# A change to a kernel

A Trainium2 kernel in raw Bass. Each change is traced through the code before it is run; then its result is given, and at the end why.

## The inputs

From the reference program:

~~~python
D_MODEL = 1024
BATCH = 1
SEQ = 256
DEPTH = 2
DEC_BATCH = 8
DEC_SEQ = 1
PAST_LEN = 1024
PAGE_SIZE = 128
N_AB = (DEPTH + 1) // 2
N_C = DEPTH // 2
H_A = 8
DH_A = 64
MOBA_BLOCK = 256
MOBA_TOPK = 3
MOBA_Q_BLOCK = 16
H_B = 8
DK_B = 64
DV_B = 64
RET_CHUNK = 128
H_C = 8
DH_C = D_MODEL // H_C
MLSTM_CHUNK = 128
D_FF = 11 * D_MODEL // 4
CONV_W = 3
ROPE_THETA = 10000.0
EPS = 1e-6
W_A = H_A * DH_A
W_B = H_B * DV_B
W_C = H_C * DH_C
IN_AB = 3 * W_A + 2 * H_B * DK_B + 2 * W_B
IN_C = 4 * W_C + 2 * H_C
AB_SPLITS = (W_A, 2 * W_A, 3 * W_A, 3 * W_A + H_B * DK_B, 3 * W_A + 2 * H_B * DK_B, 3 * W_A + 2 * H_B * DK_B + W_B)
C_SPLITS = (W_C, 2 * W_C, 3 * W_C, 4 * W_C, 4 * W_C + H_C)
F32 = jnp.float32
kernel_name = "moba_retnet_mlstm_convffn_step"
~~~

The reference program's inputs, by name, type and shape:

~~~text
x_prompt: float32 [1, 256, 1024]
x_sample: float32 [8, 1, 1024]
cache_k: float32 [1, 80, 128, 8, 64]
cache_v: float32 [1, 80, 128, 8, 64]
page_table: int32 [8, 8]
state_ret: float32 [1, 8, 8, 64, 64]
state_mlstm_C: float32 [1, 8, 8, 128, 128]
state_mlstm_n: float32 [1, 8, 8, 128]
state_mlstm_m: float32 [1, 8, 8]
state_ffn_conv: float32 [2, 8, 2, 2816]
ab_norm_g: float32 [1, 1024]
ab_w_in: float32 [1, 1024, 3584]
ab_ret_norm_g: float32 [1, 512]
ab_w_out: float32 [1, 1024, 1024]
c_norm_g: float32 [1, 1024]
c_w_in: float32 [1, 1024, 4112]
c_gate_bias: float32 [1, 2, 8]
c_out_norm_g: float32 [1, 1024]
c_w_out: float32 [1, 1024, 1024]
ffn_norm_g: float32 [2, 1024]
ffn_w1: float32 [2, 1024, 2816]
ffn_w3: float32 [2, 1024, 2816]
ffn_conv_w: float32 [2, 3, 2816]
ffn_conv_b: float32 [2, 2816]
ffn_w2: float32 [2, 2816, 1024]
final_norm_g: float32 [1024]
~~~

## The kernel

This version passes the check below. Parts that the changes do not touch are left out, as marked.

~~~python
from contextlib import ExitStack
import concourse.bass as bass
import numpy as np
from concourse import mybir
F32 = mybir.dt.float32
F32R = mybir.dt.float32r
I32 = mybir.dt.int32
ALU = mybir.AluOpType
ACT = mybir.ActivationFunctionType
AX = mybir.AxisListType.X
P = 128
D = 1024
KT = D // P
TP = 256
NB = 8
T = TP + NB
# ... lines 17 to 19 left out
H = 8
DA = 64
# ... lines 22 to 26 left out
EPS = 1e-6
# ... lines 28 to 31 left out
RING = 4
# ... lines 33 to 35 left out
C_ID, C_PERM, C_BONES = 0, 128, 256
C_COS, C_SIN = 384, 384 + T
C_AMASK = C_SIN + T
C_RDIFF = C_AMASK + 384
C_MMASK = C_RDIFF + 384
C_RDEC = C_MMASK + 384
C_GAM = C_RDEC + 16
C_QSEL = C_GAM + 4
# ... lines 44 to 59 stand in the diff
ROPED = list(range(0, 8)) + list(range(12, 20))
JOBS1 = [(n, t, half) for n, t in (("q", 2), ("k", 2), ("v", 2), ("k", 0), ("k", 1), ("v", 0), ("v", 1)) for half in (0, 1)]
CRING = 3
EXP_MAX = 41.0
def jobs_until(u):
    return sum(len(v) for k, v in JOBS_AFTER.items() if k <= u)
# ... lines 66 to 92 left out
def build(nc, consts, x_prompt, x_sample, cache_k, cache_v, page_table, state_ret, state_mlstm_C, state_mlstm_n,
# ... lines 94 to 97 left out
    with ExitStack() as ctx:
        sems = {}
        def sem(name):
            if name not in sems:
                sems[name] = ctx.enter_context(nc.semaphore(name))
            return sems[name]
# ... lines 104 to 111 left out
        raw = [sbuf(ctx, f"w_raw{i}", [P, 8, 256]) for i in range(RING)]
        with ExitStack() as st:
            w_pairs = [sbuf(st, f"v_far{i}", [P, 2, 512]) for i in range(2 * RING)]
        whi = [sbuf(ctx, f"w_hi{i}", [P, 8, P], F32R) for i in range(RING)]
        wlo = [sbuf(ctx, f"w_lo{i}", [P, 8, P], F32R) for i in range(RING)]
# ... lines 117 to 123 left out
        actA = [sbuf(ctx, "actA_hi", [P, KT, T], F32R), sbuf(ctx, "actA_lo", [P, KT, T], F32R)]
        cst = sbuf(ctx, "cst", [P, NCONST])
# ... lines 126 to 131 left out
        rstd = sbuf(ctx, "rstd", [P, T])
        var = sbuf(ctx, "var", [P, T])
        nwt = sbuf(ctx, "nwt", [P, T])
        bank = [ctx.enter_context(nc.psum_tensor(f"bank{i}", [P, 512], F32)) for i in range(8)]
        with ExitStack() as st:
            z0 = sbuf(st, "z0", [P, 28, T])
            tok = {n: sbuf(st, f"tok_{n}", [P, 2, 512]) for n in ("ka", "va", "kb", "vb")}
            tks = {n: sbuf(st, f"tks_{n}", [NB, 512]) for n in ("qa", "ka", "va", "kb", "vb")}
            kv = [sbuf(st, f"kv{i}", [P, 2, 512]) for i in range(4)]
            with ExitStack() as su:
                head_pairs = [sbuf(su, f"v_head{i}", [P, 2, 512]) for i in range(2)]
            smx = [sbuf(st, f"smx{i}", [P, 384]) for i in range(2)]
# ... lines 144 to 148 left out
            s0 = sbuf(st, "s0", [P, 4, NB, DA])
            sm = sbuf(st, "sm", [P, 80])
            pts = sbuf(st, "pts", [P, NPAGE, 64])
            rst = sbuf(st, "rst", [64, 512])
            dgs = sbuf(st, "dgs", [NB, NB, H])
            dgp = sbuf(st, "dgp", [NB, NB, H])
            pg = sbuf(st, "pg", [1, NB * NPAGE], I32)
        zf = z0[:, :, :].rearrange("p a b -> p (a b)")
        kdec = zf[:, 4 * T:4 * T + 1024].rearrange("p (t n) -> p t n", t=2)
        ovv = tok["kb"]
        prd = rst[0:NB, :]
        sqf = sq[:, :, :].rearrange("p a b -> p (a b)")
        prow = [zf[0:32, 8 * T:8 * T + PAST], sqf[0:32, 0:PAST]]
        vdg = [sqf[0:NB, 1024 + 512 * i:1536 + 512 * i].rearrange("p (b e) -> p b e", b=NB) for i in range(2)]
# ... lines 163 to 189 left out
        def as_pair(two_pages):
            return two_pages.rearrange("p (t n) -> p t n", t=2)
# ... lines 192 to 199 stand in the diff
            return 4 + (4 * b + n) % 3
        y_rows = [raw[i][:, 0:4, :].rearrange("p a b -> p (a b)") for i in range(3)]
        x_tok = zf[:, 0:2048].rearrange("p (t n) -> p t n", t=2)
# ... lines 203 to 207 left out
        perm = cst[:, C_PERM:C_PERM + P]
        bones = cst[:, C_BONES:C_BONES + P]
        cos = cst[:, C_COS:C_COS + T]
        sin = cst[:, C_SIN:C_SIN + T]
        eye8 = cst[0:NB, C_ID:C_ID + NB]
        def zt(n, c, a=0, b=T):
            return z0[:, TILE0[n] + c, a:b]
        U_IN0, U_OUT0, U_UP0, U_DN0, U_IN1, U_OUT1, U_UP1, U_DN1, U_END = np.cumsum(
            [0, 28, 8, 44, 32, 34, 8, 44, 32]).tolist()
        E_IN0, E_OUT0, E_UP0, E_DN0, E_IN1, E_OUT1, E_UP1, E_DN1, E_END = np.cumsum(
# ... lines 218 to 224 stand in the diff
            if U_OUT1 <= u < U_OUT1 + 8:
                return u // 2 + (2 if u < U_OUT1 + 4 else -2)
# ... lines 227 to 235 left out
        w_out0 = ab_w_out[0].rearrange("(k p) n -> p k n", p=P)
# ... lines 237 to 243 left out
        def _(sp):
            def load_raw(r, src, i8=0):
                if r >= RING:
                    sp.wait_ge(sem("lo_ready"), 2 * (r - RING) + 2 + i8)
                sp.dma_start(raw[r % RING][:, 0:src.shape[1], :], src).then_inc(sem(f"w_landed{r % RING}"), 16)
# ... lines 249 to 255 left out
                    sp.wait_ge(sem("k_reduced"), j - KRING + 1)
# ... lines 257 to 261 left out
            def v_pair(n, s, *freed):
# ... lines 263 to 277 left out
            loaded = 0
# ... lines 279 to 281 left out
            sp.dma_start(cst[:, C_PERM:NCONST], consts[:, C_PERM:NCONST]).then_inc(sem("const_landed"), 16)
            for n in range(1, 14):
                load_raw(n, w_in0[:, :, 256 * n:256 * n + 256])
                if n == 4:
                    sp.wait_ge(sem("pages_landed"), 16)
# ... lines 287 to 325 stand in the diff
            for b in range(NB):
                sp.dma_start(ret_sample[0, b].rearrange("(c q) d e -> (q d) c e", q=2), s0[:, :, b, :]).then_inc(sem("s0_landed"), 16)
# ... lines 328 to 342 left out
            sp.wait_ge(sem("lo_ready"), U_IN1 - 2 * RING + 2)
# ... lines 344 to 369 left out
            sp.wait_ge(sem("lo_ready"), U_OUT1 + 8)
# ... lines 371 to 383 left out
        def _(pool):
# ... lines 385 to 406 left out
            def split_lo(u):
                pool.wait_ge(sem("hi_ready"), u + 1)
                if u == LOOK:
                    pool.wait_ge(sem("lo_ready"), LOOK)
                G.tensor_tensor(wlo[u % RING][:], raw[u // 2 % RING][:, :, first_col(u):first_col(u) + P],
                                whi[u % RING][:].bitcast(F32), ALU.subtract).then_inc(sem("lo_ready"), 1)
            def rope_cos(u):
                r = ROPED.index(u)
                pool.wait_ge(sem("evac"), u + 1)
# ... lines 416 to 422 left out
                pool.wait_ge(sem("sin_prod"), r + 1)
                pool.wait_ge(sem("cos_prod"), r + 1)
                G.tensor_tensor(z0[:, u, :], smx[r % 2][:, 0:T], rmk[r % 2][:, 0:T], ALU.add).then_inc(sem("roped"), 1)
            for u in range(28):
                if u + LOOK < 28:
                    split_lo(u + LOOK)
                if u == 2:
                    pool.wait_ge(sem("ss_done"), 1)
                    G.memset(q2[:].bitcast(F32), 0.0).then_inc(sem("pool_set"), 1)
                if u - 1 in ROPED:
# ... lines 433 to 444 stand in the diff
                                tks["vb"][:, DA * h:DA * h + DA].unsqueeze(1).to_broadcast([NB, NB, DA]),
                                ALU.mult).then_inc(sem("v_diag"), 1)
            pool.wait_ge(sem("gate_act"), 1)
# ... lines 448 to 453 stand in the diff
                for s in range(4):
                    G.memset(ffa[s][:, 0:2], 0.0).then_inc(sem("pool_set"), 1)
# ... lines 456 to 475 left out
            pool.wait_ge(sem("lo_ready"), U_IN1 + 30)
# ... lines 477 to 479 left out
            pool.wait_ge(sem("jobs_out"), len(JOBS) + 6)
# ... lines 481 to 501 left out
            pool.wait_ge(sem("gate_act"), 2)
# ... lines 503 to 506 left out
                    pool.wait_ge(sem("gate_act"), a - 27)
                G.tensor_tensor(z1[:, a:b, :], z1[:, a:b, :], z1[:, a - 8:b - 8, :], ALU.mult).then_inc(sem("mix_gated"), 1)
            for h in range(1, H, 2):
                pool.wait_ge(sem("mix_hi"), H // 2 + h + 2)
                pool.wait_ge(sem("mix_lo"), 5 + h)
                G.tensor_tensor(actA[1][:, h, :], z1[:, 8 + h, :], actA[0][:, h, :].bitcast(F32), ALU.subtract).then_inc(sem("mix_lo"), 1)
            ffn_pool(1, 3)
        @block.scalar
        def _(act):
# ... lines 516 to 531 left out
                    act.wait_ge(sem("mm_done"), u - RING + 1 + i8)
                nk = row_tiles(u)[1]
                A(whi[u % RING][:, 0:nk, :], raw[pair_of(u) % RING][:, 0:nk, first_col(u):first_col(u) + P], ACT.Copy
                  ).then_inc(sem("hi_ready"), 1)
# ... lines 536 to 541 left out
            def rsqrt_seed(name, n, src, tmp, dst):
                act.preload_act_table_set("natural_log_exp_and_others")
                act.wait_ge(sem(f"{name}_var"), n)
                A(tmp, src, ACT.Ln).then_inc(sem("ln_done"), 1)
                lns[0] += 1
                act.wait_ge(sem("ln_done"), lns[0])
                A(dst, tmp, ACT.Exp, scale=-0.5).then_inc(sem(f"{name}_seed"), 1)
# ... lines 549 to 580 left out
                    A(dst, bank[5 + n % 2][0:dst.shape[0], :], ACT.Copy, scale=scale).then_inc(sem("jobs_out"), 1)
            def samp_rows(g, t):
                act.wait_ge(sem("samp_st"), 2 * g + t + 1)
                A(prow[g][:, 512 * t:512 * t + 512], bank[4][0:32, :], ACT.Copy).then_inc(sem("samp_rows"), 1)
            def samp_exp(g):
                act.wait_ge(sem("samp_bias"), g + 1)
                for n in range(NBLK):
                    blk = prow[g][:, MOBA_BLOCK * n:MOBA_BLOCK * n + MOBA_BLOCK]
                    A(blk, blk, ACT.Exp, bias=sm[0:32, 24 + n:25 + n],
                      accum_out=sm[0:32, 32 + n:33 + n]).then_inc(sem("samp_exp"), 1)
                A(sm[0:32, 36:37], sm[0:32, 68:69], ACT.Exp, bias=sm[0:32, 28:29]).then_inc(sem("samp_exp"), 1)
            def samp_pt_out(g):
                act.wait_ge(sem("samp_pt"), g + 1)
                A(pts[:, :, 32 * g:32 * g + 32], bank[4][:, 256:512].rearrange("p (a b) -> p a b", a=NPAGE), ACT.Copy
                  ).then_inc(sem("samp_pt_out"), 1)
            def evac(u):
                act.wait_ge(sem("mm_done"), u + 1)
                A(z0[:, u, :], bank[in0_bank(u)][:, 0:T], ACT.Copy, scale=DA ** -0.5 if u < 4 or 16 <= u < 20 else 1.0
                  ).then_inc(sem("evac"), 1)
            for u in range(U_LATE):
# ... lines 601 to 604 left out
                if u == 0:
# ... lines 606 to 611 left out
                    for l in range(2):
                        act.wait_ge(sem("param_t"), 4 + l)
                        A(convb[l][:].rearrange("p b j f -> p (b j f)"), bank[5 + l][:, 0:352], ACT.Copy).then_inc(sem("param_out"), 1)
                    A(pick3[:], cst[0:64, C_HMASK:C_HMASK + 8], ACT.Copy).then_inc(sem("param_out"), 1)
# ... lines 616 to 623 stand in the diff
                act.dma_start(os_[0].rearrange("b o h d -> (b o) (h d)"), tks[n][:]).then_inc(sem("stored"), 16)
            n_stored += 4
# ... lines 626 to 639 left out
                    act.wait_ge(sem("attn_pv"), h - 1)
                A(ptt[h % 2][:], bank[6][:, 0:384], ACT.Copy).then_inc(sem("attn_pt_out"), 1)
            def attn_out(c):
                act.wait_ge(sem("attn_pv"), 2 * c + 2)
                A(actA[0][:, c, 0:TP], bank[0][:, 0:TP], ACT.Copy).then_inc(sem("attn_hi"), 1)
            def ret_mask(h):
                if h >= 2:
                    act.wait_ge(sem("ret_pv"), h - 1)
                A(rmk[h % 2][:], cst[:, C_RDIFF:C_RDIFF + 384], ACT.Exp, scale=LOG_G[h]).then_inc(sem("ret_mask"), 1)
# ... lines 649 to 716 stand in the diff
                    if n < 7:
                        split_hi(u0 + n + LOOK + 1)
# ... lines 719 to 759 left out
                        act.dma_start(o.rearrange("t (f p) -> t f p", p=P), rows).then_inc(sem("stored"), 16)
# ... lines 761 to 779 left out
            act.wait_ge(sem("stored"), 16 * n_stored)
            act.wait_ge(sem("s0_landed"), 32 * NB)
# ... lines 782 to 807 left out
            act.dma_start(m_prompt[0, 0].rearrange("(h o) -> h o", o=1), g8[:, 2:3]).then_inc(sem("stored"), 16)
# ... lines 809 to 814 left out
                A(dst, bank[4 + n % 4][0:dst.shape[0], :], ACT.Copy).then_inc(sem("jobs_out"), 1)
# ... lines 816 to 823 left out
                    act.wait_ge(sem("jobs_out"), len(JOBS) + 2)
                    A(q3[0:NB, :], ts1["q"][:], ACT.Copy).then_inc(sem("rows_hi"), 1)
                if j == 4:
                    act.wait_ge(sem("jobs_out"), len(JOBS) + 4)
# ... lines 828 to 837 left out
            act.dma_start(m_sample[0], s8[:, 11, :]).then_inc(sem("stored"), 16)
# ... lines 839 to 842 left out
                    act.wait_ge(sem("rows_lo"), 4)
# ... lines 844 to 850 left out
                A(z1[:, h, 0:TP], b[:, 0:TP], ACT.Square).then_inc(sem("head_sq"), 1)
# ... lines 852 to 866 left out
                        A(z1[:, 24:30, :], z1[:, 24:30, :], ACT.Sigmoid).then_inc(sem("gate_act"), 1)
# ... lines 868 to 874 left out
            A(z1[:, 0:8, TP:T], z1[:, 16:24, TP:T], ACT.Square).then_inc(sem("head_sq"), 1)
# ... lines 876 to 878 left out
                A(z1[:, c, :], z1[:, c, :], ACT.Sigmoid).then_inc(sem("gate_act"), 1)
            act.wait_ge(sem("head_out"), 3 * H)
            act.wait_ge(sem("mm_done"), U_OUT1)
            for h in range(H):
                act.wait_ge(sem("ret_mix"), H // 2 + h + 1)
                A(actA[0][:, h, :], z1[:, 8 + h, :], ACT.Copy).then_inc(sem("mix_hi"), 1)
                if h == 2:
                    act.dma_start(C_prompt[0, 0].rearrange("h e d -> e h d"), tk1["k"][:, 0, :].rearrange("p (h d) -> p h d", h=H)
                                  ).then_inc(sem("stored"), 16)
# ... lines 888 to 895 left out
                    act.dma_start(n_prompt[0, 0], R_A[:, 0:DC]).then_inc(sem("stored"), 16)
# ... lines 897 to 899 left out
            act.wait_ge(sem("stored"), 16 * n_stored)
# ... lines 901 to 911 left out
            act.wait_ge(sem("stored"), 16 * n_stored)
            act.wait_ge(sem("row_stored"), 32)
        @block.vector
        def _(dve):
# ... lines 916 to 921 left out
            def split_lo(u, i8=0):
                if u >= U_END:
                    return
                dve.wait_ge(sem("hi_ready"), u + 1 + i8)
                nk = row_tiles(u)[1]
                V.tensor_tensor(wlo[u % RING][:, 0:nk, :], raw[pair_of(u) % RING][:, 0:nk, first_col(u):first_col(u) + P],
                                whi[u % RING][:, 0:nk, :].bitcast(F32), ALU.subtract).then_inc(sem("lo_ready"), 1)
# ... lines 929 to 955 left out
            for rot in (cos, sin):
                step(V.tensor_tensor(rot, rot, rstd[:], ALU.mult))
            def rope_sin(u):
                r = ROPED.index(u)
# ... lines 960 to 966 stand in the diff
                    dve.wait_ge(sem("q_b"), b + 1)
                    dve.wait_ge(sem(f"kv_landed{j % KRING}"), 32 * (j // KRING + 1))
                    V.tensor_tensor(kv[j % KRING][:], kv[j % KRING][:], bank[QUERY_BANK[b]][:, :].unsqueeze(1).to_broadcast([P, 2, 512]),
# ... lines 970 to 973 left out
                                    kv[(j - 1) % KRING][:].rearrange("p t (h d) -> p t h d", h=H), AX, ALU.add).then_inc(sem("k_reduced"), 1)
            def own_scores():
                dve.wait_ge(sem("jobs_out"), JOBS.index(("t", "ka", 2)) + 1)
                step(V.tensor_tensor(prd, tks["qa"][:], tks["ka"][:], ALU.mult))
# ... lines 978 to 980 left out
            def samp_choose(g):
                dve.wait_ge(sem("samp_rows"), 2 * g + 2)
# ... lines 983 to 1002 left out
            def samp_norm(g):
                dve.wait_ge(sem("samp_exp"), 5 * g + 5)
                step(V.tensor_reduce(sm[0:32, 37:38], sm[0:32, 32:37], AX, ALU.add))
                step(V.reciprocal(sm[0:32, 38:39], sm[0:32, 37:38]))
                V.tensor_scalar(sm[0:32, 39:40], sm[0:32, 36:37], sm[0:32, 38:39], None, ALU.mult).then_inc(sem("samp_p"), 1)
                V.tensor_scalar(prow[g], prow[g], sm[0:32, 38:39], None, ALU.mult).then_inc(sem("samp_p"), 1)
            def own_weights(g):
                dve.wait_ge(sem("own_s"), g + 2)
                V.tensor_tensor(dgp[:, 4 * g:4 * g + 4, :], bank[4][0:NB, 0:32].rearrange("p (b h) -> p b h", b=4),
                                eye8[:, 4 * g:4 * g + 4].unsqueeze(2).to_broadcast([NB, 4, H]), ALU.mult).then_inc(sem("own_diag"), 1)
            for u in range(U_LATE):
                if u - 1 in ROPED:
                    rope_sin(u - 1)
# ... lines 1016 to 1033 stand in the diff
                V.tensor_reduce(sm[:, 5 + 2 * s:6 + 2 * s], smx[s][:, 128:384], AX, ALU.max, negate=True).then_inc(sem("attn_nmax"), 1)
            def attn_norm(h):
# ... lines 1036 to 1040 left out
            def attn_lo(c):
                dve.wait_ge(sem("attn_hi"), c + 1)
                V.tensor_tensor(actA[1][:, c, 0:TP], bank[0][:, 0:TP], actA[0][:, c, 0:TP].bitcast(F32),
                                ALU.subtract).then_inc(sem("attn_lo"), 1)
            def ret_weights(h):
# ... lines 1046 to 1069 stand in the diff
            for t in range(2):
# ... lines 1071 to 1093 stand in the diff
            for c in range(4):
                V.scalar_tensor_tensor(z0[:, c, :], z0[:, 24 + c, :], gains[:, G_RET + c:G_RET + c + 1], z0[:, 20 + c, :],
                                       ALU.mult, ALU.mult).then_inc(sem("ret_mix"), 1)
            for c in range(4):
# ... lines 1098 to 1113 stand in the diff
                                ALU.add).then_inc(sem("x_ready"), 1)
            def out_proj(stage, u0, e0, g, dst):
                for n in range(8):
                    split_lo(u0 + n + LOOK)
                    dve.wait_ge(sem("mm_done"), u0 + n + 1)
# ... lines 1119 to 1132 left out
                    dve.wait_ge(sem("mm_done"), u + 1 + i8)
# ... lines 1134 to 1177 left out
                            dve.wait_ge(sem("mm_done"), u_dn + 8 * c + j + 1)
# ... lines 1179 to 1190 left out
                dve.wait_ge(sem("mm_done"), U_IN1 + t + 1)
# ... lines 1192 to 1199 left out
                V.tensor_tensor(dst, ts1[name][:], src.bitcast(F32), ALU.subtract).then_inc(sem("rows_lo"), 1)
            def in1(e, c, scale, i8=0):
                dve.wait_ge(sem("mm_done"), U_IN1 + e + 1 + i8)
# ... lines 1203 to 1311 left out
                dve.wait_ge(sem("mix_hi"), H // 2 + h + 2)
                if h:
                    dve.wait_ge(sem("mix_lo"), 5 + h)
                V.tensor_tensor(actA[1][:, h, :], z1[:, 8 + h, :], actA[0][:, h, :].bitcast(F32), ALU.subtract).then_inc(sem("mix_lo"), 1)
# ... lines 1316 to 1345 left out
        def _(pe):
# ... lines 1347 to 1349 left out
            def claim(b, name, value):
                if b in last_reader:
                    pe.wait_ge(*last_reader[b])
                last_reader[b] = (sem(name), value)
# ... lines 1354 to 1396 left out
            def query(b):
                claim(QUERY_BANK[b], "k_mult", 4 * b + 4)
                if b == 0:
                    pe.wait_ge(sem("rows_lo"), 1)
                    pe.wait_ge(sem("param_out"), 7)
                M(bank[QUERY_BANK[b]][:, :], pick3[:, b:b + 1].to_broadcast([64, P]), q2[:], start=True, stop=True).then_inc(sem("q_b"), 1)
            def samp_st(g, t):
                pe.wait_ge(sem("k_reduced"), 16 * g + 16)
                claim(4, "samp_rows", 2 * g + t + 1)
                for q in range(4):
                    ins = TR(bank[4][0:32, P * q:P * q + P],
                             sc_all[:, 4 * t + q, 4 * g:4 * g + 4, :].rearrange("p b h -> p (b h)"), ident)
                ins.then_inc(sem("samp_st"), 1)
            def own_column():
                claim(4, "own_diag", 2)
                pe.wait_ge(sem("own_diag"), 1)
                for g in range(2):
# ... lines 1414 to 1433 stand in the diff
            def v_round(n):
                g, i = n // 4, n % 4
                pe.wait_ge(sem("samp_pt_out"), g + 1)
                pe.wait_ge(sem(f"v_landed{n}"), 128)
                for t in range(2):
                    for s in range(4):
                        b, page = 4 * g + s, 2 * i + t
                        ins = M(v_out(g, s), pts[:, page, 8 * b:8 * b + 8], v_home[n][s][:, t, :], start=False, stop=page == NPAGE - 1)
                        if t:
                            ins.then_inc(sem("v_used"), 1)
            def in0_unit(u):
                claim(in0_bank(u), "evac", u + 1)
                unit(u, in0_bank(u), actA, ready=("norm_lo", 0) if u == 0 else None)
            for u in range(U_LATE):
                in0_unit(u)
                if u == 0:
# ... lines 1450 to 1458 left out
                    for l in range(2):
                        claim(5 + l, "param_out", 5 + l)
                        for q in range(4):
                            ins = TR(bank[5 + l][:, 88 * q:88 * q + 88], cb_rows[l][:, q, :], ident[0:88, 0:88])
# ... lines 1463 to 1471 stand in the diff
                    for t in range(2):
                        M(bank[6][:, t:t + 1], rstd[0:1, P * t:P * t + P], ones[0:1, 0:1], start=True, stop=True)
                    M(bank[6][0:NB, 2:3], rstd[0:1, TP:T], ones[0:1, 0:1], start=True, stop=True).then_inc(sem("param_t"), 1)
                for n in range(jobs_until(u - 1), jobs_until(u)):
# ... lines 1476 to 1489 stand in the diff
                for t in range(3):
                    ins = TR(bank[6][:, P * t:P * t + P], smx[h % 2][:, P * t:P * t + P], ident)
# ... lines 1492 to 1496 left out
            def attn_pv(h):
                c, r = h // 2, 64 * (h % 2)
                if h % 2 == 0:
                    claim(0, "attn_lo", c + 1)
                pe.wait_ge(sem("attn_pt_out"), h + 1)
                v = tok["va"]
                causal_pv(bank[0][r:r + 64, :], v[:, 0, DA * h:DA * h + DA], v[:, 1, DA * h:DA * h + DA], ptt[h % 2]
                          ).then_inc(sem("attn_pv"), 1)
# ... lines 1505 to 1510 left out
            def ret_pv(h):
# ... lines 1512 to 1514 left out
                pe.wait_ge(sem("ret_masked"), h + 1)
                v = tok["vb"]
# ... lines 1517 to 1608 stand in the diff
                for n in range(8):
                    b = (e0 + n) % RING
# ... lines 1611 to 1839 left out
~~~

## The check

Each version is built for the chip and then run in the instruction-level simulator with its race detector on. The run must end, and the outputs must be finite and agree with the reference within bounds. A version can fail by a data race, a semaphore race, a deadlock, NaN or inf, wrong values, a read of memory that it has not written, or a refusal by the build. The simulator fills memory that was never written with NaN and refuses most reads of bytes that still belong to an earlier tile.

## Change 1, to the kernel above

~~~diff
--- before.py
+++ after.py
@@ -44,16 +44,18 @@
 C_HMASK = C_QSEL + 4
 NCONST = C_HMASK + 8
 G_AB, G_RET, G_C, G_OUT, G_FFN, G_FIN = 0, 8, 12, 20, 28, 44
-JOBS_AFTER = {5: [("t", "qa", 2)], 10: [("t", "ka", 0), ("t", "ka", 1), ("t", "ka", 2)],
-              13: [("t", "va", 0), ("t", "va", 1), ("t", "va", 2)], 21: [("t", "kb", 0), ("t", "kb", 1), ("t", "kb", 2)],
-              24: [("t", "vb", 0), ("t", "vb", 1), ("t", "vb", 2)]}
+JOBS_AFTER = {5: [("t", "qa", 2)], 10: [("t", "ka", 0), ("t", "ka", 1)], 11: [("t", "ka", 2)],
+              13: [("t", "va", 0), ("t", "va", 1)], 14: [("t", "va", 2)], 21: [("t", "kb", 0), ("t", "kb", 1)],
+              22: [("t", "kb", 2)], 24: [("t", "vb", 0), ("t", "vb", 1)], 25: [("t", "vb", 2)]}
 JOBS = [j for u in sorted(JOBS_AFTER) for j in JOBS_AFTER[u]]
-QUERY_AFTER = {6: 0, 9: 1, 12: 2, 16: 3, 20: 4, 21: 5}
-QUERY_BANK = (3, 7, 3, 7, 3, 7, 4, 7)
+QUERY_AFTER = {6 + 2 * b: b for b in range(8)}
+QUERY_BANK = (3, 7) * 4
+ROPE_BANK = (4, 2)
+SQ_BANK = (0, 1, 2, 5)
 KRING = 6
 KPAIRS = 32
-K_FROM = [0] * 8 + [1, 2, 3, 5, 6, 7, 9, 10, 11, 12, 13, 14, 15, 16, 19, 21, 22]
-K_LOADED = {4: 6, 10: 7, 11: 9, 12: 12, 13: 15}
+K_FROM = [0] * 8 + [2, 4, 6, 8, 10, 12, 14, 15, 17, 19, 20, 22, 24, 26, 28, 30, 33]
+K_LOADED = {6: 6, 9: 8, 10: 12, 11: 16, 12: 19, 13: 23}
 U_LATE = 24
 MIX_BANK = (4, 6, 7, 0, 1, 5, 4, 6)
 TILE0 = {"qa": 0, "ka": 4, "va": 8, "qb": 12, "kb": 16, "vb": 20, "gb": 24}
@@ -192,8 +194,8 @@
         raw_pairs = [as_pair(raw[r][:, 4 * i:4 * i + 4, :].rearrange("p a b -> p (a b)")) for r in (2, 3, 0, 1) for i in range(2)]
         act_pairs = [as_pair(a[:, 4 * T:4 * T + 1024]) for a in far]
         misc_pairs = act_pairs + [tok["ka"], as_pair(zf[:, 20 * T:20 * T + 1024])]
-        v_home = [raw_pairs[0:4], raw_pairs[4:8], w_pairs[0:4], w_pairs[4:8], kv[0:4], misc_pairs,
-                  head_pairs + [tok["va"], as_pair(zf[:, 16 * T:16 * T + 1024])], kv[0:4]]
+        v_home = [raw_pairs[0:4], raw_pairs[4:8], kv[0:4], w_pairs[0:4], w_pairs[4:8], misc_pairs, kv[0:4],
+                  head_pairs + [tok["va"], as_pair(zf[:, 16 * T:16 * T + 1024])]]
         ww = [cst[:, C_AMASK:C_AMASK + 384], cst[:, C_RDIFF:C_RDIFF + 384]]
         R_I, R_F, R_D, R_T, R_B, R_A, R_M, R_E = (sq[0:H, n, :] for n in range(8))
         def seq_bank(b, n):
@@ -218,7 +220,7 @@
             [0, 28, 8, 44, 8, 34, 8, 44, 8]).tolist()
         y_bank = {(0, 0): 4, (0, 1): (E_DN1 + 4) % RING, (1, 0): 5, (1, 1): 6, (2, 0): (E_DN1 + 5) % RING, (2, 1): (E_DN1 + 6) % RING}
         def in0_bank(u):
-            return u % 3 if u < U_LATE else (u - U_LATE) % 2
+            return u % 2
         def first_col(u):
             return H if u == U_IN1 + 1 else P * (u % 2)
         def pair_of(u):
@@ -287,39 +289,37 @@
                 for j in range(loaded, K_LOADED.get(n, loaded)):
                     k_pages(j)
                 loaded = K_LOADED.get(n, loaded)
-            for r, upto in enumerate((20, 23, 26, 29)):
+            for r, upto in enumerate((27, 30, 32, 32)):
                 for j in range(loaded, upto):
                     k_pages(j)
                 loaded = upto
                 for s in range(2 * (r % 2), 2 * (r % 2) + 2):
                     v_pair(r // 2, s, ("lo_ready", 22 + 2 * r))
-            for j in range(loaded, KPAIRS):
-                k_pages(j)
-            for s in range(4):
-                v_pair(2, s, ("mm_done", 25 + s))
-            for s in range(4):
-                v_pair(3, s)
-            for s in range(4):
-                v_pair(4, s, ("k_reduced", 31 + s if s < 2 else 25 + s))
-            v_pair(5, 0)
-            v_pair(5, 1)
-            v_pair(5, 2, ("stored", 64))
-            v_pair(5, 3)
-            def out0_raw(n, used):
-                sp.wait_ge(sem("v_used"), used)
-                load_raw(U_OUT0 // 2 + n, w_out0[:, :, 256 * n:256 * n + 256])
             sp.wait_ge(sem("k_reduced"), KPAIRS)
             for b in range(NB):
                 sp.dma_start(s0[:, :, b, :], state_ret[0, b].rearrange("(c q) d e -> (q d) c e", q=2)
                              ).then_inc(sem("s0_landed"), 16)
+            for s in range(4):
+                v_pair(2, s)
+            for s in range(4):
+                v_pair(3, s, ("mm_done", 25 + s))
+            for s in range(4):
+                v_pair(4, s)
+            v_pair(5, 0)
+            v_pair(5, 1)
+            v_pair(5, 2, ("stored", 64))
+            v_pair(5, 3, ("jobs_out", len(JOBS)))
+            def out0_raw(n, used):
+                sp.wait_ge(sem("v_used"), used)
+                load_raw(U_OUT0 // 2 + n, w_out0[:, :, 256 * n:256 * n + 256])
             out0_raw(0, 2)
-            v_pair(6, 0, ("attn_pv", H), ("ret_pv", H))
-            v_pair(6, 1)
-            v_pair(6, 2)
-            v_pair(6, 3)
             for s in range(4):
-                v_pair(7, s, ("v_used", 17 + s))
+                v_pair(6, s, ("v_used", 9 + s))
             out0_raw(1, 4)
+            v_pair(7, 0, ("attn_pv", H), ("ret_pv", H))
+            v_pair(7, 1)
+            v_pair(7, 2)
+            v_pair(7, 3)
             out0_raw(2, 6)
             out0_raw(3, 8)
             sp.wait_ge(sem("s_new"), 4)
@@ -433,12 +433,13 @@
                     rope_add(u - 1)
                 if u in ROPED:
                     rope_cos(u)
-            pool.wait_ge(sem("evac"), 28)
-            G.tensor_tensor(z0[:, 24:28, :], z0[:, 24:28, :], rstd[:].unsqueeze(1).to_broadcast([P, 4, T]), ALU.mult
-                            ).then_inc(sem("mix_gated"), 1)
             pool.wait_ge(sem("jobs_out"), len(JOBS))
             pool.wait_ge(sem("q_b"), NB)
             for h in range(H):
+                if h == 2:
+                    pool.wait_ge(sem("evac"), 28)
+                    G.tensor_tensor(z0[:, 24:28, :], z0[:, 24:28, :], rstd[:].unsqueeze(1).to_broadcast([P, 4, T]), ALU.mult
+                                    ).then_inc(sem("mix_gated"), 1)
                 if h >= 2:
                     pool.wait_ge(sem("kv_outer"), h - 1)
                 G.tensor_tensor(vdg[h % 2], eye8.unsqueeze(2).to_broadcast([NB, NB, DA]),
@@ -448,6 +449,11 @@
             pool.wait_ge(sem("ob_prompt"), 4)
             pool.wait_ge(sem("ob_sample"), 2)
             G.tensor_tensor(z0[:, 24:28, :], z0[:, 24:28, :], z0[:, 8:12, :], ALU.mult).then_inc(sem("mix_gated"), 1)
+            pool.wait_ge(sem("v_used"), 20)
+            for n in range(2):
+                pool.wait_ge(sem("hi_ready"), U_OUT0 + n + 1)
+                G.tensor_tensor(wlo[(U_OUT0 + n) % RING][:], raw[(U_OUT0 + n) // 2 % RING][:, :, P * n:P * n + P],
+                                whi[(U_OUT0 + n) % RING][:].bitcast(F32), ALU.subtract).then_inc(sem("lo_ready"), 1)
             def ffn_pool(l, stage):
                 add_squares(stage)
                 pool.wait_ge(sem("x_ready"), 8 * (stage + 1))
@@ -616,8 +622,8 @@
                 if u == 4:
                     act.wait_ge(sem("param_t"), 6)
                     A(rcol[:, 0:3], bank[6][:, 0:3], ACT.Copy).then_inc(sem("param_out"), 1)
-                if u == 23:
-                    samp_rows(0, 0)
+                if u in (20, 21):
+                    samp_rows(0, u - 20)
             act.wait_ge(sem("jobs_out"), len(JOBS) - 3)
             for n, op, os_ in (("ka", k_prompt, k_sample), ("va", v_prompt, v_sample)):
                 act.dma_start(op[0, 0].rearrange("(t p) h d -> p t (h d)", p=P), tok[n][:]).then_inc(sem("stored"), 16)
@@ -649,68 +655,67 @@
             def ob_out(c):
                 act.wait_ge(sem("ret_pv"), 2 * c + 2)
                 A(z0[:, 8 + c, 0:TP], bank[1][:, 0:TP], ACT.Copy).then_inc(sem("ob_prompt"), 1)
-            samp_rows(0, 1)
+            samp_exp(0)
             act.wait_ge(sem("roped"), 16)
             for h in range(H):
                 attn_exp(h)
                 if h == 0:
                     evac(24)
                     evict_jobs(jobs_until(23), jobs_until(24))
+                    samp_rows(1, 0)
                 if h >= 1:
                     attn_scale(h - 1)
                 if h >= 2:
                     attn_pt(h - 2)
                 if h == 1:
-                    samp_exp(0)
                     evac(25)
+                    evict_jobs(jobs_until(24), jobs_until(25))
+                    samp_pt_out(0)
                 if h == 2:
+                    samp_rows(1, 1)
                     evac(26)
                 if h >= 1:
                     ret_mask(h - 1)
                 if h == 2:
                     evac(27)
-                if h == 4:
-                    samp_pt_out(0)
+                if h == 3:
+                    samp_exp(1)
                 if h >= 3 and h % 2:
                     attn_out((h - 3) // 2)
                 if h >= 4 and h % 2 == 0:
                     ob_out((h - 4) // 2)
                 if h == 6:
-                    samp_rows(1, 0)
-                if h == 7:
-                    samp_rows(1, 1)
+                    samp_pt_out(1)
             attn_scale(H - 1)
             attn_pt(H - 2)
             ret_mask(H - 1)
+            act.wait_ge(sem("mix_gated"), 1)
+            A(z0[:, 24:28, :], z0[:, 24:28, :], ACT.Silu).then_inc(sem("gate_act"), 1)
             ob_out(2)
             attn_pt(H - 1)
-            samp_exp(1)
-            attn_out(3)
             ob_out(3)
-            act.wait_ge(sem("ret_state"), 1)
-            A(rst[:], bank[3][0:64, :], ACT.Copy).then_inc(sem("ob_prompt"), 1)
-            samp_pt_out(1)
-            act.wait_ge(sem("ob_prompt"), 5)
-            act.wait_ge(sem("stored"), 16 * n_stored)
-            act.dma_start(ret_prompt[0, 0].rearrange("h d e -> d h e"), rst[:].rearrange("p (h e) -> p h e", h=H)
-                          ).then_inc(sem("stored"), 16)
-            n_stored += 1
-            act.wait_ge(sem("mix_gated"), 1)
-            A(z0[:, 24:28, :], z0[:, 24:28, :], ACT.Silu).then_inc(sem("gate_act"), 1)
             act.wait_ge(sem("ob_sample"), 2)
             A(z0[:, 0:4, :], z0[:, 8:12, :], ACT.Square).then_inc(sem("head_sq"), 1)
-            rsqrt_seed("ret", 4, z0[:, 4:8, :], z0[:, 12:16, :], z0[:, 20:24, :])
+            attn_out(3)
             act.wait_ge(sem("v_used"), 16)
             for n in range(2):
+                split_hi(U_OUT0 + n)
+            rsqrt_seed("ret", 4, z0[:, 4:8, :], z0[:, 12:16, :], z0[:, 20:24, :])
+            for n in (2, 3):
                 split_hi(U_OUT0 + n)
             act.wait_ge(sem("v_used"), 24)
             for c in range(4):
                 act.wait_ge(sem("ret_mix"), c + 1)
                 A(actA[0][:, 4 + c, :], z0[:, c, :], ACT.Copy).then_inc(sem("mix_hi"), 1)
             act.wait_ge(sem("samp_o"), 1)
-            A(actA[0][:, 0:4, TP:T], bank[5][:, 0:32].rearrange("p (c b) -> p c b", c=4), ACT.Copy).then_inc(sem("mix_hi"), 1)
-            for n in (2, 3):
-                split_hi(U_OUT0 + n)
+            A(actA[0][:, 0:4, TP:T], bank[4][:, 0:32].rearrange("p (c b) -> p c b", c=4), ACT.Copy).then_inc(sem("mix_hi"), 1)
+            act.wait_ge(sem("ret_state"), 1)
+            A(rst[:], bank[6][0:64, :], ACT.Copy).then_inc(sem("ob_prompt"), 1)
+            act.wait_ge(sem("ob_prompt"), 5)
+            act.wait_ge(sem("stored"), 16 * n_stored)
+            act.dma_start(ret_prompt[0, 0].rearrange("h d e -> d h e"), rst[:].rearrange("p (h e) -> p h e", h=H)
+                          ).then_inc(sem("stored"), 16)
+            n_stored += 1
             act.wait_ge(sem("stored"), 16 * n_stored)
             def out_inputs(stage, u0, g):
                 for n in range(8):
@@ -960,7 +965,7 @@
                 dve.wait_ge(sem("swapped"), r + 1)
                 if r >= 2:
                     dve.wait_ge(sem("roped"), r - 1)
-                V.tensor_tensor(smx[r % 2][:, 0:T], bank[4][:, 0:T], sin, ALU.mult).then_inc(sem("sin_prod"), 1)
+                V.tensor_tensor(smx[r % 2][:, 0:T], bank[ROPE_BANK[r % 2]][:, 0:T], sin, ALU.mult).then_inc(sem("sin_prod"), 1)
             def k_step(j):
                 if j < KPAIRS:
                     b = j // 4
@@ -1016,18 +1021,21 @@
                 if u == 6:
                     dve.wait_ge(sem("rows_hi"), 1)
                     dve.wait_ge(sem("jobs_out"), 1)
-                    V.tensor_tensor(q2[32:32 + NB, :], tks["qa"][:], q2[0:NB, :].bitcast(F32), ALU.subtract).then_inc(sem("rows_lo"), 1)
+                    V.tensor_tensor(q2[32:32 + NB, :], bank[5][0:NB, :], q2[0:NB, :].bitcast(F32), ALU.subtract).then_inc(sem("rows_lo"), 1)
                 if u == 12:
                     own_scores()
+                if u == 22:
+                    samp_choose(0)
                 for j in range(K_FROM[u], K_FROM[u + 1]):
                     k_step(j)
+            samp_norm(0)
             dve.wait_ge(sem("roped"), 16)
             def attn_max(h):
                 s = h % 2
                 dve.wait_ge(sem("attn_s"), h + 1)
                 if h >= 2:
                     dve.wait_ge(sem("attn_pt"), h - 1)
-                V.tensor_tensor(smx[s][:], bank[2 + h % 2][:, 0:384], cst[:, C_AMASK:C_AMASK + 384], ALU.add
+                V.tensor_tensor(smx[s][:], bank[2][:, 0:384], cst[:, C_AMASK:C_AMASK + 384], ALU.add
                                 ).then_inc(sem("attn_masked"), 1)
                 dve.wait_ge(sem("attn_masked"), h + 1)
                 V.tensor_reduce(sm[:, 4 + 2 * s:5 + 2 * s], smx[s][:, 0:128], AX, ALU.max, negate=True)
@@ -1046,24 +1054,32 @@
                 dve.wait_ge(sem("ret_s"), h + 1)
                 dve.wait_ge(sem("ret_mask"), h + 1)
                 V.tensor_tensor(rmk[h % 2][:], bank[5][:, 0:384], rmk[h % 2][:], ALU.mult).then_inc(sem("ret_masked"), 1)
+            def state_new(c):
+                dve.wait_ge(sem("kv_outer"), 2 * c + 2)
+                if c == 0:
+                    dve.wait_ge(sem("s0_landed"), 16 * NB)
+                s0c = s0[:, c, :, :].rearrange("p b e -> p (b e)")
+                V.scalar_tensor_tensor(s0c, s0c, cst[:, C_GAM + c:C_GAM + c + 1], bank[3][:, :], ALU.mult, ALU.add
+                                       ).then_inc(sem("s_new"), 1)
             for h in range(H):
                 attn_max(h)
-                if h == 0:
-                    samp_choose(0)
                 if h >= 1:
                     attn_norm(h - 1)
-                if h == 2:
-                    samp_norm(0)
-                for j in range(22 + 2 * h, min(24 + 2 * h, KPAIRS + 1)):
-                    k_step(j)
+                if h == 1:
+                    own_weights(0)
                 if h >= 2:
                     ret_weights(h - 2)
+                if h == 2:
+                    samp_choose(1)
+                if 3 <= h < 7:
+                    state_new(h - 3)
                 if h == 4:
-                    own_weights(0)
+                    samp_norm(1)
+                if h == 6:
+                    own_weights(1)
                 if h >= 3 and h % 2:
                     attn_lo((h - 3) // 2)
             attn_norm(H - 1)
-            samp_choose(1)
             ret_weights(H - 2)
             ret_weights(H - 1)
             attn_lo(3)
@@ -1071,23 +1087,13 @@
                 V.tensor_tensor(kdec[:, t, :].rearrange("p (h d) -> p h d", h=H), tok["kb"][:, t, :].rearrange("p (h d) -> p h d", h=H),
                                 cst[:, C_RDEC + 8 * t:C_RDEC + 8 * t + 8].unsqueeze(2).to_broadcast([P, H, DA]),
                                 ALU.mult).then_inc(sem("ret_masked"), 1)
-            samp_norm(1)
-            def state_new(c):
-                dve.wait_ge(sem("kv_outer"), 2 * c + 2)
-                s0c = s0[:, c, :, :].rearrange("p b e -> p (b e)")
-                V.scalar_tensor_tensor(s0c, s0c, cst[:, C_GAM + c:C_GAM + c + 1], bank[c][:, :], ALU.mult, ALU.add
-                                       ).then_inc(sem("s_new"), 1)
-            own_weights(1)
-            dve.wait_ge(sem("s0_landed"), 16 * NB)
-            for c in range(4):
-                state_new(c)
             dve.wait_ge(sem("ret_o"), 2)
             for q in range(2):
                 V.tensor_copy(z0[64 * q:64 * q + 64, 8:12, TP:T],
-                              bank[q][64 * q:64 * q + 64, 0:32].rearrange("p (c b) -> p c b", c=4)).then_inc(sem("ob_sample"), 1)
+                              bank[4][64 * q:64 * q + 64, 0:32].rearrange("p (c b) -> p c b", c=4)).then_inc(sem("ob_sample"), 1)
             for c in range(4):
                 dve.wait_ge(sem("ret_ss"), c + 1)
-                V.tensor_scalar(z0[:, 4 + c, :], bank[c][:, 0:T], 1.0 / DA, EPS, ALU.mult, ALU.add).then_inc(sem("ret_var"), 1)
+                V.tensor_scalar(z0[:, 4 + c, :], bank[SQ_BANK[c]][:, 0:T], 1.0 / DA, EPS, ALU.mult, ALU.add).then_inc(sem("ret_var"), 1)
             dve.wait_ge(sem("ret_var"), 4)
             newton("ret", 1, z0[:, 4:8, :], z0[:, 0:4, :], z0[:, 20:24, :])
             dve.wait_ge(sem("mix_gated"), 2)
@@ -1098,16 +1104,14 @@
                 dve.wait_ge(sem("mix_hi"), c + 1)
                 V.tensor_tensor(actA[1][:, 4 + c, :], z0[:, c, :], actA[0][:, 4 + c, :].bitcast(F32), ALU.subtract
                                 ).then_inc(sem("mix_lo"), 1)
-            dve.wait_ge(sem("lo_ready"), U_OUT0)
-            for n in range(2):
-                split_lo(U_OUT0 + n)
             dve.wait_ge(sem("v_used"), 32)
             for t in range(2):
-                V.tensor_tensor(ovv[:, t, :].rearrange("p (h d) -> p h d", h=H), bank[7 - t][:, :].rearrange("p (h d) -> p h d", h=H),
+                V.tensor_tensor(ovv[:, t, :].rearrange("p (h d) -> p h d", h=H), bank[(7, 3)[t]][:, :].rearrange("p (h d) -> p h d", h=H),
                                 cst[:, C_HMASK:C_HMASK + 8].unsqueeze(2).to_broadcast([P, H, DA]), ALU.mult).then_inc(sem("samp_own"), 1)
             dve.wait_ge(sem("mix_hi"), 5)
-            V.tensor_tensor(actA[1][:, 0:4, TP:T], bank[5][:, 0:32].rearrange("p (c b) -> p c b", c=4),
+            V.tensor_tensor(actA[1][:, 0:4, TP:T], bank[4][:, 0:32].rearrange("p (c b) -> p c b", c=4),
                             actA[0][:, 0:4, TP:T].bitcast(F32), ALU.subtract).then_inc(sem("mix_lo"), 1)
+            dve.wait_ge(sem("lo_ready"), U_OUT0 + 2)
             split_lo(U_OUT0 + 2)
             def residual(stage, e, d, g, dst, i=0):
                 V.tensor_tensor(x[:, bass.ds(d + i, 1), :], x[:, bass.ds(d + i, 1), :], bank[e % RING][:, 0:T].unsqueeze(1),
@@ -1414,20 +1418,21 @@
                     ins = M(bank[4][0:32, g:g + 1], dgs[:, 4 * g:4 * g + 4, :].rearrange("p b h -> p (b h)"), ones[0:NB, 0:1],
                             start=True, stop=True)
                 ins.then_inc(sem("own_s"), 1)
-            def samp_turn(g):
+            def own_turn(g):
                 claim(4, "own_diag", g + 3)
                 pe.wait_ge(sem("samp_p"), 2 * g + 1)
                 M(bank[4][0:NB, 0:32], sm[0:32, 39:40].to_broadcast([32, NB]), ident[0:32, 0:32], start=True, stop=True
                   ).then_inc(sem("own_s"), 1)
+            def samp_turn(g):
                 claim(4, "samp_pt_out", g + 1)
                 pe.wait_ge(sem("samp_p"), 2 * g + 2)
                 for page in range(NPAGE):
                     ins = TR(bank[4][:, 256 + 32 * page:288 + 32 * page], prow[g][:, P * page:P * page + P], ident[0:32, 0:32])
                 ins.then_inc(sem("samp_pt"), 1)
             def v_out(g, s):
-                return bank[7 - g][32 * s:32 * s + H, :]
+                return bank[(7, 3)[g]][32 * s:32 * s + H, :]
             def v_own(g):
-                claim(7 - g, "samp_own", g + 1)
+                claim((7, 3)[g], "samp_own", g + 1)
                 pe.wait_ge(sem("own_diag"), g + 3)
                 for s in range(4):
                     M(v_out(g, s), dgp[:, 4 * g + s, :], tks["va"][:], start=True, stop=False)
@@ -1463,9 +1468,9 @@
                         ins.then_inc(sem("param_t"), 1)
                 if u - 1 in ROPED:
                     r = ROPED.index(u - 1)
-                    claim(4, "sin_prod", r + 1)
+                    claim(ROPE_BANK[r % 2], "sin_prod", r + 1)
                     pe.wait_ge(sem("evac"), u)
-                    M(bank[4][:, 0:T], perm, z0[:, u - 1, :], start=True, stop=True).then_inc(sem("swapped"), 1)
+                    M(bank[ROPE_BANK[r % 2]][:, 0:T], perm, z0[:, u - 1, :], start=True, stop=True).then_inc(sem("swapped"), 1)
                 if u == 4:
                     claim(6, "param_out", 8)
                     pe.wait_ge(sem("dve_step"), 5)
@@ -1476,14 +1481,16 @@
                     job(n)
                 if u in QUERY_AFTER:
                     query(QUERY_AFTER[u])
-                if u >= 22:
-                    samp_st(0, u - 22)
+                if u in (20, 21):
+                    samp_st(0, u - 20)
+                if u == 22:
+                    own_column()
             def attn_s(h):
                 c, r = h // 2, 64 * (h % 2)
-                claim(2 + h % 2, "attn_masked", h + 1)
+                claim(2, "attn_masked", h + 1)
                 q, k = z0[r:r + 64, c, :], z0[r:r + 64, 4 + c, :]
-                M(bank[2 + h % 2][:, 0:128], q[:, 0:128], k[:, 0:128], start=True, stop=True)
-                M(bank[2 + h % 2][:, 128:384], q[:, 128:256], k[:, 0:256], start=True, stop=True).then_inc(sem("attn_s"), 1)
+                M(bank[2][:, 0:128], q[:, 0:128], k[:, 0:128], start=True, stop=True)
+                M(bank[2][:, 128:384], q[:, 128:256], k[:, 0:256], start=True, stop=True).then_inc(sem("attn_s"), 1)
             def attn_p(h):
                 claim(6, "attn_pt_out", h + 1)
                 pe.wait_ge(sem("attn_p"), 2 * h + 2)
@@ -1517,92 +1524,95 @@
                 causal_pv(bank[1][r:r + 64, :], v[:, 0, DA * h:DA * h + DA], v[:, 1, DA * h:DA * h + DA], rmk[h % 2]
                           ).then_inc(sem("ret_pv"), 1)
             def ret_state():
-                claim(3, "ob_prompt", 5)
+                claim(6, "ob_prompt", 5)
                 pe.wait_ge(sem("ret_masked"), H + 2)
                 for h in range(H):
                     for t in range(2):
-                        ins = M(bank[3][0:64, DA * h:DA * h + DA], kdec[:, t, DA * h:DA * h + DA],
+                        ins = M(bank[6][0:64, DA * h:DA * h + DA], kdec[:, t, DA * h:DA * h + DA],
                                 tok["vb"][:, t, DA * h:DA * h + DA], start=t == 0, stop=t == 1)
                 ins.then_inc(sem("ret_state"), 1)
             def state_update(h):
                 c, r = h // 2, 64 * (h % 2)
                 if h % 2 == 0:
-                    claim(c, "s_new", c + 1)
+                    claim(3, "s_new", c + 1)
                 pe.wait_ge(sem("v_diag"), h + 1)
-                M(bank[c][r:r + 64, :], tks["kb"][:, DA * h:DA * h + DA], vdg[h % 2].rearrange("p b e -> p (b e)"),
+                M(bank[3][r:r + 64, :], tks["kb"][:, DA * h:DA * h + DA], vdg[h % 2].rearrange("p b e -> p (b e)"),
                   start=True, stop=True).then_inc(sem("kv_outer"), 1)
             def ret_o(q, c):
                 if c == 0:
                     pe.wait_ge(sem("s_new"), 4)
-                    claim(q, "ob_sample", q + 1)
+                    if q == 0:
+                        claim(4, "ob_sample", 2)
                 r = slice(64 * q, 64 * q + 64)
                 for b in range(NB):
-                    ins = M(bank[q][r, 8 * c + b:8 * c + b + 1], s0[r, c, b, :], zt("qb", c)[r, TP + b:TP + b + 1],
+                    ins = M(bank[4][r, 8 * c + b:8 * c + b + 1], s0[r, c, b, :], zt("qb", c)[r, TP + b:TP + b + 1],
                             start=True, stop=True)
                 if c == 3:
                     ins.then_inc(sem("ret_o"), 1)
             def ret_squares(c):
                 pe.wait_ge(sem("head_sq"), 1)
-                claim(c, "ret_var", c + 1)
-                M(bank[c][:, 0:T], bones, z0[:, c, :], start=True, stop=True).then_inc(sem("ret_ss"), 1)
+                claim(SQ_BANK[c], "ret_var", c + 1)
+                M(bank[SQ_BANK[c]][:, 0:T], bones, z0[:, c, :], start=True, stop=True).then_inc(sem("ret_ss"), 1)
             attn_s(0)
-            attn_s(1)
             in0_unit(24)
-            own_column()
             for n in range(jobs_until(23), jobs_until(24)):
                 job(n)
-            query(6)
+            samp_st(1, 0)
+            attn_s(1)
             for h in range(1, H + 1):
+                if h == 1:
+                    own_turn(0)
                 if h >= 3:
                     ret_pv(h - 3)
                 attn_p(h - 1)
                 if h + 1 < H:
                     attn_s(h + 1)
+                if h == 1:
+                    in0_unit(25)
+                    for n in range(jobs_until(24), jobs_until(25)):
+                        job(n)
+                    samp_turn(0)
                 if h == 2:
                     in0_unit(26)
-                    query(7)
                     pe.wait_ge(sem("jobs_out"), len(JOBS))
                 if h >= 2:
                     attn_pv(h - 2)
                 ret_s(h - 1)
                 if h == 1:
-                    in0_unit(25)
+                    samp_st(1, 1)
                 if h == 2:
                     in0_unit(27)
-                if h == 4:
-                    samp_turn(0)
+                if 2 <= h < 6:
+                    state_update(2 * h - 4)
+                    state_update(2 * h - 3)
                 if h == 5:
+                    own_turn(1)
+                if h == 6:
+                    samp_turn(1)
+                if h == 3:
                     v_own(0)
-                if h >= 5:
-                    v_round(h - 5)
-                if h >= 6 and h < 8:
-                    samp_st(1, h - 6)
-            attn_pv(H - 1)
+                if h == 7:
+                    v_own(1)
+                if h >= 3:
+                    v_round(h - 3)
+                if h >= 7:
+                    for c in range(4):
+                        ret_o(h - 7, c)
             ret_pv(H - 2)
             ret_pv(H - 1)
-            ret_state()
+            attn_pv(H - 1)
             pe.wait_ge(sem("attn_lo"), 4)
             pe.wait_ge(sem("ob_prompt"), 4)
-            for h in range(4):
-                state_update(h)
-            samp_turn(1)
-            for h in range(4, 8):
-                state_update(h)
-            v_own(1)
-            v_round(4)
-            for q in range(2):
-                for c in range(4):
-                    ret_o(q, c)
-            v_round(5)
             for c in range(4):
                 ret_squares(c)
             v_round(6)
+            ret_state()
             v_round(7)
-            claim(5, "mix_lo", 5)
+            claim(4, "mix_lo", 5)
             pe.wait_ge(sem("samp_own"), 2)
             for t in range(2):
                 for c in range(4):
-                    ins = M(bank[5][:, 8 * c + 4 * t:8 * c + 4 * t + 4], ovv[:, t, P * c:P * c + P],
+                    ins = M(bank[4][:, 8 * c + 4 * t:8 * c + 4 * t + 4], ovv[:, t, P * c:P * c + P],
                             cst[:, C_QSEL:C_QSEL + 4], start=True, stop=True)
             ins.then_inc(sem("samp_o"), 1)
             def out_proj(stage, u0, e0, ready=None):
~~~

### Trace

1. The diff, in order.
 - Constants: the third job of each group moves one unit later; queries run at u = 6+2b; `QUERY_BANK` is (3,7) only; `ROPE_BANK`, `SQ_BANK`, `K_FROM` and `K_LOADED` are new or changed.
 - `v_home`: rounds 2, 3, 4 become kv, w_pairs[0:4], w_pairs[4:8]; rounds 6 and 7 swap.
 - `in0_bank` becomes u % 2.
 - SP: the s0 load moves early; the v_pair order and waits change.
 - Pool: gate multiply moves to h == 2; Pool takes `wlo` of units 28 and 29.
 - ACT: samp_rows, samp_exp and samp_pt_out move early; Silu moves; the `rst` copy reads bank 6 at the end.
 - DVE: rope banks; q2 low part reads bank 5; samp_choose(0) at u 22; state_new inside the head loop, bank 3; ret_o result in bank 4; squares in `SQ_BANK`.
 - PE: samp_turn split in two; attn_s on bank 2 only; state_update, v_own and ret_o inside the loop; `ret_state()` moves behind ret_squares and v_round(6), to bank 6.

2. Lengths. `K_FROM` has 8 + 17 = 25 entries, and `K_FROM[u + 1]` reaches index 24 at u = 23, value 33 = KPAIRS+1. First trip: u = 7 runs j = 0, 1 after query 0 at PE u = 6. Middle: u = 15 runs j = 15, 16; b = 4 was queried at u = 14. Last: u = 23 runs 30, 31, 32; b = 7 was queried at u = 20.

3. Can a query block PE for ever? Query b claims the bank of b-2, which needs k_mult 4(b-2)+4. Query 2 (u 10) needs j = 3, DVE u 8. Query 5 (u 16) needs j = 15, DVE u 15. Query 7 (u 20) needs j = 23, DVE u 19. DVE is always asked for a lower u.

4. Do SP's k loads stall the weights? At n = 9, j = 7 needs k_reduced 2, reached by k_step(2) at u 8, whose weights are pair 4. At n = 13, j = 22 needs k_reduced 17, reached at u 16, pair 8. The weights were loaded before each wait, so no cycle arises.

5. q2 reads bank 5 directly. Job 0 uses bank 5 (`bank[5 + n % 2]`). DVE waits `jobs_out` 1 and `rows_hi` 1 first. Would job 2 overwrite bank 5 while DVE reads? Query 0 on PE at u 6 waits `rows_lo` 1, and job 2 comes at u 10. PE's order closes it.

6. Bank 4: even rope trips, last r = 14 at PE u 19. samp_st(0,0) at u 20 claims against sin_prod 15; samp_st(0,1) against samp_rows 1; own_column at u 22 against samp_rows 2. ACT evicts samp_rows at u 20 and 21. samp_choose(0) at DVE u 22 depends on PE through u 22, which needs no later DVE step. prow[0] is z0 tiles 8 to 11; their readers are the va jobs at u 13 and 14, which ACT evicts in order before u 20.

7. Weight homes. w_pairs were allocated where `whi` and `wlo` then lie: indices 0-3 on whi, 4-7 on wlo, 4 KiB each. Round 3 loads whi[s] after `("mm_done", 25 + s)`, unit 24+s. Round 4 on wlo follows mm_done 28. v_used climbs 4 a round, so ACT's wait for 16 covers rounds 0 to 3 before split_hi, and Pool's wait for 20 covers round 4 before writing wlo. Round 6 reuses kv after 9+s, matching round 2. These hold.

8. Bank 3: last query there is b = 6; state_update(0) at h = 2 claims it with k_mult 28. state_new(c) runs at DVE h = 3 to 6, PE pairs at h = 2 to 5; v_own(1) at h = 7 claims against s_new 4. s0_landed 128 comes from loads behind lo_ready 28 and k_reduced 32. No cycle.

9. Bank 4 late: own_turn(1) at h 5, samp_turn(1) at h 6, ret_o at h 7 and 8 claimed against samp_pt_out 2. ACT's samp_exp(1) at h 3 needs DVE's samp_choose(1) at h 2, which needs samp_rows 4 from ACT h 2, fed by PE h 1. Forward only.

10. ret_state. It reads `kdec[:, t, ...]` on PE, where `kdec = zf[:, 4 * T:4 * T + 1024]`. With T = 264 that is flat columns 1056 to 2079, inside z0 tiles 4 to 7 (1056 to 2111). DVE fills it after the head loop and raises ret_masked to H+2 = 10. Who overwrites z0 tiles 4 to 7 next? DVE does: `V.tensor_scalar(z0[:, 4 + c, :], bank[SQ_BANK[c]][:, 0:T], ...)` after `dve.wait_ge(sem("ret_ss"), c + 1)`.

11. Before the change PE issued ret_state ahead of ret_squares. The Trainium skill's TensorE page says matmuls complete in program order, so ret_ss then implied that kdec had been read. Now PE issues ret_squares(0..3), then v_round(6), then ret_state(). ret_ss 1 to 4 therefore come before any read of kdec.

12. Does another wait hold the DVE write back? Between the kdec writes and the ret_var writes DVE waits on `ret_o` 2 (PE, h = 8) and `ret_ss`. Neither follows ret_state. The semaphore `ret_state` is awaited only by ACT for the rst copy.

13. Does something order the read after the write instead? ret_state's waits are the bank 6 claim (attn_pt_out 8) and ret_masked 10; v_round(6) waits samp_pt_out 2 and v_landed6. v_pair(6) waits v_used 9 to 12. None follows ret_var. So PE's reads of columns 1056 to 2079 and DVE's writes of z0 tiles 4 to 7 are unordered. With c = 0, DVE writes columns 1056 to 1319, which ret_state reads as token tile t = 0, heads 0 to 4. c = 1 writes 1320 to 1583, c = 3 1848 to 2111.

14. In time the write is likely to come first, since ret_squares need only bank waits while v_round(6) stands between, so ret_prompt would also be wrong. The Newton step and the ACT seed read the same tiles, which does not add an order.

15. Remaining places: SQ_BANK 0, 1 are free after attn_lo 4 and ob_prompt 4, both waited on; bank 2's last reader is attn_masked 8, bank 5's is ret_masked through its claim. The bank 6 output of ret_state is read by ACT after `ret_state`. Nothing earlier in the run was found to fail.

16. Forecast: the kdec overwrite exists on every schedule, because no semaphore connects the two accesses. The race detector should report it ahead of any output comparison, and wrong values in the prompt state would be the consequence.

Verdict before the run: it fails with a data race (chance of passing: 4 in 100).

### Result

The version deadlocked.

~~~text
DeadlockException: Deadlock detected!
simulate(): machine quiescent with 17 timeline(s) still parked — deadlock:
  core 0 I-10900: parked on SemWait { wait: SyncWait { sync_type: semaphore, id: 108, ant_name: Some("lo_ready"), wait_mode: sem_ge_reg, wait_value: None, wait_reg: Some("SP_tmp_1972") }, receive_overhead_ns: 0 }
  core 0 I-2477: parked on SemWait { wait: SyncWait { sync_type: semaphore, id: 159, ant_name: Some("ob_sample"), wait_mode: sem_ge_imm, wait_value: Some(2), wait_reg: None }, receive_overhead_ns: 35 }
  core 0 I-3115: parked on SemWait { wait: SyncWait { sync_type: semaphore, id: 159, ant_name: Some("ob_sample"), wait_mode: sem_ge_imm, wait_value: Some(2), wait_reg: None }, receive_overhead_ns: 8 }
  core 0 I-4629: parked on SemWait { wait: SyncWait { sync_type: semaphore, id: 197, ant_name: Some("attn_hi"), wait_mode: sem_ge_imm, wait_value: Some(4), wait_reg: None }, receive_overhead_ns: 7 }
[cut]
~~~

## Trying a fix

The cut message shows two waits for `ob_sample` 2 and one for `attn_hi` 4. ACT waits `ob_sample` 2 before `attn_out(3)`, the fourth `attn_hi`. DVE waits that count in `attn_lo(3)`, ahead of both `ob_sample` increments: a cycle, set off by moving `attn_out(3)` below the Square. The other `ob_sample` wait is Pool's; `lo_ready` likely follows. `attn_out(3)` must precede ACT's wait; this leaves DVE's order alone. The hang hides a further fault. Steps 10 to 14 found the `kdec` overwrite: `ret_state()` must precede `ret_squares`, so that `ret_ss` covers its reads. The Square also reads what `ob_out(3)` wrote on ACT, now without the old `ob_prompt` wait; count 4 restores that wait, though with `attn_out(3)` behind `ob_out(3)` the `attn_hi` 4 that DVE awaits ahead of both `ob_sample` increments already covers it.

~~~diff
--- before.py
+++ after.py
@@ -695,7 +695,8 @@
             attn_pt(H - 1)
             ob_out(3)
+            attn_out(3)
+            act.wait_ge(sem("ob_prompt"), 4)
             act.wait_ge(sem("ob_sample"), 2)
             A(z0[:, 0:4, :], z0[:, 8:12, :], ACT.Square).then_inc(sem("head_sq"), 1)
-            attn_out(3)
             act.wait_ge(sem("v_used"), 16)
             for n in range(2):
@@ -1604,8 +1605,8 @@
             pe.wait_ge(sem("attn_lo"), 4)
             pe.wait_ge(sem("ob_prompt"), 4)
+            ret_state()
             for c in range(4):
                 ret_squares(c)
             v_round(6)
-            ret_state()
             v_round(7)
             claim(4, "mix_lo", 5)
~~~

`attn_out(3)` needs only `attn_pv` 8, which PE reaches after ACT's `attn_pt(H - 1)`, so `attn_lo(3)` and then `ob_sample` can follow. `ret_state()` needs `ret_masked` 10, raised by DVE before it waits for anything from the squares, and its bank 6 claim is already met; no new cycle appears. The remaining risk is a further race in the reordered tail or in left-out lines, which the deadlock kept from view. Chance of passing: 77 in 100.

The patched version passed the check.

The pass confirms that the cycle is gone: `attn_out(3)` now precedes ACT's `ob_sample` wait. The version was not run on a chip. It cures the deadlock. The `kdec` reorder and the `ob_prompt` 4 wait were not tested alone, so neither is proven by the run. Given up is the late place of `ret_state()`; a DVE wait for `ret_state` 1 before the `ret_var` writes would likely keep it.

## Why change 1 failed

The rule comes from the code: each engine meets its own waits in program order, so a step that feeds another engine must not stand behind a wait which that engine satisfies only afterwards. The Trainium skill's PSUM page calls the ScalarE and VectorE queues strict FIFO, so a chip would hang too (not run). Before the change ACT ran `attn_out(3)` ahead of its `ob_sample` wait, which made DVE's order harmless.

The trace in hindsight. No step set ACT's new tail against DVE's. Step 12 listed DVE's waits only after the `kdec` writes, so it passed over `attn_lo(3)` directly above them. Step 15 took "free after attn_lo 4 and ob_prompt 4, both waited on" as settled, assuming that `attn_lo` reaches 4, and closed with "Nothing earlier in the run was found to fail".

Step 16 and the verdict of a data race are false as forecasts. Step 14's "ret_squares need only bank waits" is also false: `ret_squares` waits on `head_sq` 1, and PE's waits on `attn_lo` 4 and `ob_prompt` 4 stand directly before it. PE stops at the first of these, so the `kdec` overwrite does not happen "on every schedule"; the failing version does not reach it.

The overlap in steps 10 to 13 does follow from the printed lines: `kdec` lies in z0 tiles 4 to 7, and nothing orders the reads before the writes. It is a second fault, latent behind the deadlock, which no run showed by itself. In the patched version `ret_state()` stands ahead of `ret_squares`, so the order that step 11 describes holds again.

To carry over. When a change reorders steps on one engine's queue, list every semaphore the moved step raises and each wait now ahead of it, then check that the engine satisfying that wait does not first wait, directly or through another engine, on the moved step.
